# Two-layer trunk: attention heads, long convolution, pooling and gated feed-forward

A Trainium2 kernel in Tile, and a series of changes to it. Each change is traced through the code, then its result is given.

Two main threads, one for each half, walk the same list of weight tiles, and `schedule` interleaves them with helper threads while the code is traced. Weights arrive in fp32 `wraw` tiles by DMA, are split into fp16 high and low parts in `wspl` tiles, and each 128-row block of a product is three matmuls into a one-bank `ps` tile. After three plain pairs per half, `ffn_joint` handles both halves together with seven products for each 2x2 block, collected in the banks X, Y and Z. Activations, partial sums and residuals share the 70 slots of tag `g`. Tile derives the semaphores from the tracked accesses, and the tensor engine and the sync queue keep the order in which the code is written.

## The inputs

The reference program's inputs, by name, type and shape:

~~~text
x_prompt: float32 [1, 512, 1024]
x_sample: float32 [1, 512, 1024]
p_prompt: float32 [2, 1, 512, 256]
p_sample: float32 [2, 1, 512, 256]
norm_mix: float32 [2, 1024]
w_in: float32 [2, 1024, 3072]
ret_decay_fwd: float32 [2, 4]
ret_decay_bwd: float32 [2, 4]
ret_gn: float32 [2, 512]
hy_short_conv: float32 [2, 3, 768]
hy_w1: float32 [2, 33, 64]
hy_b1: float32 [2, 64]
hy_freq: float32 [2, 64]
hy_w2: float32 [2, 64, 64]
hy_b2: float32 [2, 64]
hy_w3: float32 [2, 64, 1024]
hy_bias: float32 [2, 2, 256]
pool_w: float32 [2, 4, 64, 64]
pool_scale: float32 [2, 256]
w_out: float32 [2, 1024, 1024]
norm_ffn: float32 [2, 1024]
ffn_w_up: float32 [2, 1024, 5632]
ffn_conv: float32 [2, 3, 2816]
ffn_w_down: float32 [2, 2816, 1024]
ple_w: float32 [2, 256, 1024]
ple_gate_w: float32 [2, 1024, 1024]
ple_norm: float32 [2, 1024]
norm_final: float32 [1024]
~~~

## The kernel

This version passes the check below. Parts that the changes do not touch are left out, as marked.

~~~python
from contextlib import ExitStack
import numpy as np
import concourse.bass as bass
import concourse.tile as tile
from concourse import mybir
from concourse._compat import with_exitstack
F32 = mybir.dt.float32
F16 = mybir.dt.float16
ACTF = mybir.ActivationFunctionType
ALU = mybir.AluOpType
PSUM = bass.MemoryType.PSUM
DRAM = bass.MemoryType.DRAM
T = 512
DM = 1024
NB = DM // 128
DEPTH = 2
HEADS = 4
DFF = 2816
NPAIR = DFF // 128
PARTS = [(0, 6), (6, 12), (12, 18), (18, 22)]
JOINT = 3
HYW = 256
EPS = 1e-6
WS = 64.0
QS = 8.0
PS = 8.0
VS = 4.0
MIXS = 16.0
FFS = 8.0
RS = 64.0
KS = 16384.0
LAG = 5
PLAIN = 3
LOOSE = {"fg": 2, "fu": 2, "o7": 1, "s7": 1, "q0": 1}
SOON = 100
GATED = 8
START = (5.0, 14.0, 3.0)
EARLY = "pl1"
FILTERS = (("r", 0), ("n", 0), ("i", 0), ("i", 1), ("r", 2), ("r", 3), ("i", 2), ("i", 3), ("r", 1))
LAT = {
    "cs": (0.9, 8.0),
    "h": (0.0, 8.0),
    "hb": (0.0, 13.0),
    "pool": (0.0, 15.0),
    "fold": (0.0, 7.0),
    "tok": (0.9, 4.0),
    "spec": (0, 14.0),
    "inv": (0, 11.0),
# ... lines 49 to 52 left out
    "x": (0, 3.0),
    "act": (0, 2.5),
    "xs": (0.0, 1.5),
    "e": (0.0, 3.0),
    "xf": (0.0, 4.0),
    "xfb": (0.0, 9.0),
    "tot": (7.0, 8.0),
    "rec": (2.0, 0.0),
    "recip": (8.5, 4.0),
    "pace": (0.0, 2.0),
    "sin": (14.0, 17.0),
}
AHEAD = 21.0
WBUFS = 9
RBUFS = 4
V_NMIX, V_NFFN, V_PLE, V_GN, V_HYC, V_FC, V_PSC, V_LGF, V_LGB, V_END = 0, 8, 16, 24, 28, 46, 112, 114, 118, 122
def tile_order():
    names = ["v00", "v01", "v10", "v11"]
    for h, more in enumerate((["hy0", "hy1", "hy2", "hy3"], ["hy4", "hy5", "pl0"], ["pl1"], [])):
        names += [f"q{h}", f"k{h}", f"g{h}"] + more
    names += [f"o{m}" for m in range(NB)]
    for j in range(PLAIN):
        names += [f"fg{j}", f"fu{j}"]
    tiles, steps = list(names), list(names)
    for j in range(PLAIN, NPAIR):
        tiles += [f"fg{j}", f"fu{j}"]
        seven = [f"f{j}.{q}" for q in range(7)]
        if j == PLAIN:
            steps += seven
        else:
            last = steps.pop(cut)
            steps[cut:cut] = [seven[0], last, seven[1], seven[2]]
            steps += seven[3:]
        cut = len(steps) - 1
        for t, (a, b) in enumerate(PARTS):
            if j == b - 1 and t < JOINT:
                tiles += [f"e{x}{t}_{i}" for i in range(NB // 2) for x in "ab"]
                for i in range(NB // 2 + 1):
                    now, old = ([f"e{t}_{k}.{q}" for q in range(7)] for k in (i, i - 1))
                    if i == 0:
                        steps += now[:5]
                    elif i < NB // 2:
                        steps += [now[0], old[5], now[1], now[2], old[6], now[3], now[4]]
                    else:
                        steps += old[5:]
            elif j == b - 1:
                ds = [f"d{t}_{m}" for m in range(NB)]
                tiles += ds
                steps += ds
    more = ["p0", "p1"] + [f"s{m}" for m in range(NB)]
    return tiles + more, steps + more
def step_time(name):
    if name[0] == "e":
        a, b = PARTS[int(name[1])]
        return 0.3225 * (b - a)
    if "." in name:
        return 2.58
    if name[0] == "d":
        a, b = PARTS[int(name[1])]
        return 1.29 * (b - a)
    return 10.3
TILES, STEPS = tile_order()
TILE_AT = {n: i for i, n in enumerate(TILES)}
STEP_AT = {n: i for i, n in enumerate(STEPS)}
NT, NS = len(TILES), len(STEPS)
class Trunk:
    def __init__(self, ctx, tc, io, dbg=None, depth=DEPTH):
        self.tc, self.nc, self.io, self.dbg, self.depth = tc, tc.nc, io, dbg or {}, depth
        pool = lambda name, bufs, **k: ctx.enter_context(tc.tile_pool(name=name, bufs=bufs, **k))
        self.cp = pool("const", 1)
        self.wr = pool("wraw", RBUFS)
        self.wp = pool("wsplit", WBUFS)
        self.gp = pool("gen", 70)
        self.pp = pool("pad", 4)
        self.dp = pool("decay", 2)
        self.sp = pool("stat", 12)
        self.ps = pool("psum", 8, space=PSUM)
        self.dr = pool("dram", 1, space=DRAM)
        self.wt = {}
        self.plan_weights()
    def g(self, shape=(128, T), dt=F32, name="g"):
        return self.gp.tile(list(shape), dt, tag="g", name=name)
    def bank(self, shape=(128, T), dt=F32, name="ps"):
        return self.ps.tile(list(shape), dt, tag="ps", name=name)
    def act(self, out, in_, func=ACTF.Copy, **k):
        return self.nc.scalar.activation(out=out, in_=in_, func=func, **k)
    def stt(self, out, in0, scalar, in1, op0=ALU.mult, op1=ALU.add):
        return self.nc.vector.scalar_tensor_tensor(out=out, in0=in0, scalar=scalar, in1=in1, op0=op0, op1=op1)
    def tt(self, out, in0, in1, op, eng=None):
        return (eng or self.nc.vector).tensor_tensor(out=out, in0=in0, in1=in1, op=op)
    def ts(self, out, in0, s1, s2=None, op0=ALU.mult, op1=None, eng=None):
        k = {} if op1 is None else {"op1": op1}
        return (eng or self.nc.vector).tensor_scalar(out=out, in0=in0, scalar1=s1, scalar2=s2, op0=op0, **k)
    def load(self, out, in_):
        self.nc.sync.dma_start(out=out, in_=in_)
    def store(self, out, in_):
        self.nc.scalar.dma_start(out=out, in_=in_)
    def split(self, hi, lo, src, scale=1.0, eng=None):
        self.act(hi, src, scale=scale)
        if isinstance(scale, float) and scale == 1.0:
            self.tt(lo, src, hi, ALU.subtract, eng)
        else:
            self.stt(lo, src, scale, hi, ALU.mult, ALU.subtract)
    def dump(self, name, ap):
        if name in self.dbg:
            self.nc.sync.dma_start(out=self.dbg[name], in_=ap)
# ... lines 159 to 182 left out
    def room(self):
        here = min(self.pos)
        self.live = [u for u in self.live if u >= here]
        return len(self.live) < WBUFS
    def prep(self, i):
        while self.wnext < self.need[i]:
            assert self.room()
            self.piece()
        k = i
        while k + 1 < len(self.at):
            frm = min(self.pos) if "." in STEPS[(k + 1) % NS] else i
            if self.at[k + 1] > self.at[frm] + AHEAD:
                break
            k += 1
        while self.wnext < self.need[k] and self.room():
            self.piece()
    def piece(self):
        p = self.pieces[self.wnext]
        if self.first is not None and self.wnext < GATED:
            with self.tc.issue_after(self.first.ins):
                p[0](*p[1:])
        else:
            p[0](*p[1:])
        self.wnext += 1
        self.load_raws()
    def wtile(self, l, last):
        self.live.append(l * NS + STEP_AT[last])
        return self.wp.tile([128, 2, 1024], F16, tag="wspl", name="wspl")
    def width(self, name):
        if name[0] not in "de":
            return 1024
        a, b = PARTS[int(name[1 if name[0] == "d" else 2])]
        return (b - a) * 128
    def raw_names(self, j):
        return ("fg" + j[1:], "fu" + j[1:]) if j[0] == "f" else ("ea" + j[1:], "eb" + j[1:])
    def load_raws(self, ahead=RBUFS):
        while self.lnext < min(self.freed + ahead, len(self.raws)):
            l, name = self.raws[self.lnext]
            n = self.width(name)
            raw = self.wr.tile([128, 1024], F32, tag="wraw", name="wraw")
            self.load(raw[:, :n], self.io["w"][l * NT + TILE_AT[name]][:, :n])
            self.rawt[l, name] = raw
            self.lnext += 1
    def piece_tile(self, l, name):
        n = self.width(name)
        raw = self.rawt.pop((l, name))
        spl = self.wtile(l, name)
        if 2 <= self.wnext < GATED:
            self.act(raw[:, :n], raw[:, :n], scale=WS)
            self.split(spl[:, 0, :n], spl[:, 1, :n], raw[:, :n], 1.0, self.nc.gpsimd)
        else:
            self.split(spl[:, 0, :n], spl[:, 1, :n], raw[:, :n], WS)
        self.wt[l, name] = spl
        self.freed += 1
    def piece_pair(self, l, j, k):
        names, gq = self.raw_names(j), self.nc.gpsimd
        g, u = (self.rawt[l, n] for n in names)
        n = self.width(names[0]) // 2
        a11, a12, a21, a22 = g[:, 0:n], g[:, n:2 * n], u[:, 0:n], u[:, n:2 * n]
        if k == 2:
            self.tt(a22, a21, a22, ALU.add, gq)
            self.tt(a21, a11, a21, ALU.subtract, gq)
        elif k == 3:
            self.tt(a11, a22, a11, ALU.subtract, gq)
            self.tt(a12, a12, a11, ALU.subtract, gq)
        src, qs = ((g, (0, 2)), (a22, (6,)), (u, (5, 1)), (g, (3, 4)))[k]
        w, c = self.wtile(l, f"{j}.{(2, 6, 5, 4)[k]}"), len(qs) * n
        self.split(w[:, 0, 0:c], w[:, 1, 0:c], src[:, 0:c], WS)
        for i, q in enumerate(qs):
            self.wt[l, f"{j}.{q}"] = w[:, :, i * n:(i + 1) * n]
        if k == 3:
            self.freed += 2
            for n in names:
                del self.rawt[l, n]
    def weight(self, l, name, *ss):
        i = l * NS + STEP_AT[name]
        for s in ss:
            self.pos[s] = i
        self.prep(i)
        return self.wt[l, name]
    def mm3(self, out, w, xs, n=8, order=None):
        order = list(order or range(n))
        wv = w[:, :, 0:n * 128].rearrange("p l (k f) -> p l k f", k=n)
        for i, kb in enumerate(order):
            first, last = i == 0, i == len(order) - 1
            x = xs[kb]
            self.nc.tensor.matmul(out, wv[:, 0, kb, :], x[:, 0], start=first, stop=False)
            self.nc.tensor.matmul(out, wv[:, 0, kb, :], x[:, 1], start=False, stop=False)
            self.nc.tensor.matmul(out, wv[:, 1, kb, :], x[:, 0], start=False, stop=last)
    def pass3(self, out, lh, ll, rh, rl, first, last):
        self.nc.tensor.matmul(out, lh, rh, start=first, stop=False)
        self.nc.tensor.matmul(out, lh, rl, start=False, stop=False)
        self.nc.tensor.matmul(out, ll, rh, start=False, stop=last)
    def rsqrt(self, src, n, scale):
        st = lambda nm: self.sp.tile([128, 16], F32, tag="st", name=nm)[:, :n]
        t, y = st("t"), st("y")
        self.ts(t, src, scale, EPS, ALU.mult, ALU.add)
        self.tt(y, t, self.mhalf[:, :n], ALU.pow, self.nc.gpsimd)
        return y
    def sumsq(self, acc, x, scale=1.0, eng=None):
        sq = self.g(name="sq")
        self.act(sq, x, ACTF.Square, scale=scale)
        if acc is None:
            return sq
        new = self.g(name="acc")
        self.tt(new, acc, sq, ALU.add, eng)
        return new
    def load_first(self):
        nc, cp, io = self.nc, self.cp, self.io
        self.ident = cp.tile([128, 128], F32, name="ident")
        self.ident16 = cp.tile([128, 128], F16, name="ident16")
        self.ones = cp.tile([128, 128], F32, name="ones")
        nc.vector.memset(self.ones, 1.0)
        self.mhalf = cp.tile([128, 4], F32, name="mhalf")
        nc.vector.memset(self.mhalf, -0.5)
        self.load(self.ident, io["ident"])
        nc.vector.tensor_copy(self.ident16, self.ident)
        self.identr = cp.tile([128, 128], F16, name="identr")
        self.ts(self.identr, self.ident, 1.0 / RS)
        self.vec = [cp.tile([128, V_END], F32, name=f"vec{l}") for l in range(self.depth)]
        self.load(self.vec[0], io["vec"][0])
        self.rope = cp.tile([128, 2, T], F32, name="rope")
    def consts(self):
        nc, cp, io = self.nc, self.cp, self.io
        self.fcw, self.hcw, self.pscale, self.gns = [], [], [], []
        for l in range(1, self.depth):
            self.load(self.vec[l], io["vec"][l])
        for l in range(self.depth):
            v = self.vec[l]
            f = cp.tile([128, 108], F32, name=f"scaled{l}")
            self.ts(f[:, 0:18], v[:, V_HYC:V_HYC + 18], 1.0 / WS)
            self.ts(f[:, 18:84], v[:, V_FC:V_FC + 66], 1.0 / WS)
            self.ts(f[:, 84:86], v[:, V_PSC:V_PSC + 2], MIXS)
            self.ts(f[:, 86:90], v[:, V_GN:V_GN + 4], MIXS / (PS * VS))
            self.hcw.append(f[:, 0:18])
            self.fcw.append(f[:, 18:84])
            self.pscale.append(f[:, 84:86])
            self.gns.append(f[:, 86:90])
        self.nfin = cp.tile([128, NB], F32, name="nfin")
        self.load(self.nfin, io["nfin"])
        self.ddec = self.dr.tile([self.depth, HEADS, 128, 896], F32, name="ddec")
        self.ksp = self.dr.tile([9, 128, T], F32, name="ksp")
        self.xsp = self.dr.tile([2, NB, 128, T], F32, name="xsp")
    def log_sigmoid(self, out, x, n):
        st = lambda nm: self.sp.tile([128, 16], F32, tag="st", name=nm)[:, :n]
        ax, y, s, z, p = st("ax"), st("yy"), st("ss"), st("zz"), st("pp")
        self.ts(ax, x, -1.0)
        self.tt(ax, ax, x, ALU.min)
        self.act(y, ax, ACTF.Exp)
        self.ts(z, y, 2.0, None, ALU.add)
        self.nc.vector.reciprocal(out=z, in_=z)
        self.tt(s, y, z, ALU.mult)
        self.tt(z, s, s, ALU.mult)
        nc_ = [2.0 / (2 * k + 1) for k in range(9)]
        self.ts(p, z, nc_[8], nc_[7], ALU.mult, ALU.add)
        for k in range(6, -1, -1):
            self.tt(p, p, z, ALU.mult)
# ... lines 340 to 343 left out
    def decay_thread(self, l, ev):
# ... lines 345 to 349 left out
        lg = self.cp.tile([128, 8], F32, name=f"lg{l}")
# ... lines 351 to 375 left out
    def filter_thread(self, l, ev):
# ... lines 377 to 408 left out
        S = [self.g([128, 2, HYW], name=f"fs{j}") for j in range(4)]
        D = [self.g([128, 2, HYW], name=f"fd{j}") for j in range(4)]
# ... lines 411 to 454 left out
        S = D = tot = X = dst = None
# ... lines 456 to 493 left out
    def take_filters(self, kh):
        self.kr = [kh["r", k] for k in range(4)]
        self.kd = [kh["i", k] for k in range(4)]
        self.kn = kh["n", 0]
    def conv3(self, p, w, j, n):
        c = self.g(name="conv")
        self.act(c, p, ACTF.Copy, scale=w[:, n + j:n + j + 1])
        self.stt(c[:, 1:T], p[:, 0:T - 1], w[:, j:j + 1], c[:, 1:T])
        self.stt(c[:, 0:T - 1], p[:, 1:T], w[:, 2 * n + j:2 * n + j + 1], c[:, 0:T - 1])
        return c
    def fold(self, c):
        ab = self.g([128, 2, 256], name="ab")
        self.tt(ab[:, 0], c[:, 0:256], c[:, 511:255:-1], ALU.add)
        self.tt(ab[:, 1], c[:, 0:256], c[:, 511:255:-1], ALU.subtract)
        s = self.g([128, 2, 2, 256], F16, name="abs")
        self.split(s[:, 0], s[:, 1], ab)
        return s
# ... lines 511 to 567 left out
    def load_dft(self, l):
# ... lines 569 to 579 left out
        for i in range(4):
            f = self.g([128, 2, 2, 256], F16, name="inv")
            self.load(f, self.io["dft_i"][i])
            self.inv.append(f)
    def pooling(self, p, b, rc):
        nc = self.nc
        gq = nc.gpsimd
        pad = lambda nm: self.pp.tile([128, 528], F32, tag="pad", name=nm)
        u = pad("pu")
        gq.memset(u[:, 0:8], 0.0)
        gq.memset(u[:, 520:528], 0.0)
        self.act(u[:, 8:520], p, scale=1.0 / WS)
        w2 = pad("pw2")
        self.tt(w2[:, 1:528], u[:, 0:527], u[:, 1:528], ALU.add, gq)
        w4 = pad("pw4")
        self.tt(w4[:, 2:527], w2[:, 1:526], w2[:, 3:528], ALU.add, gq)
        lo, hi = w2, w4
        if b == 1:
            w8 = pad("pw8")
            self.tt(w8[:, 4:525], w4[:, 2:523], w4[:, 6:527], ALU.add, gq)
            self.tt(w2[64:128, 8:520], w8[64:128, 4:516], w8[64:128, 12:524], ALU.add, gq)
            lo, hi = w8, w2
        m = self.g(name="pm")
        self.tt(m[0:64, :], lo[0:64, 8:520], rc[0:64, :], ALU.mult, gq)
        self.tt(m[64:128, :], hi[64:128, 8:520], rc[64:128, :], ALU.mult, gq)
        self.tt(m, m, u[:, 8:520], ALU.subtract, gq)
        return m
    def rotate(self, p):
        sw = self.g(name="sw")
        self.act(sw[0:64, :], p[64:128, :])
        self.act(sw[64:128, :], p[0:64, :])
        t = self.g(name="rt")
        self.tt(t, p, self.rope[:, 0], ALU.mult)
        self.tt(sw, sw, self.rope[:, 1], ALU.mult, self.nc.gpsimd)
        self.tt(t, t, sw, ALU.add, self.nc.gpsimd)
        r = self.g([128, 2, T], F16, name="qk")
        self.split(r[:, 0], r[:, 1], t)
        return r
    def values(self, l, hf, h, s, tp, out):
        wa, wb = self.weight(l, f"v{hf}0", s), self.weight(l, f"v{hf}1", s)
        wv = [w.rearrange("p l (k f) -> p l k f", k=4) for w in (wa, wb)]
        p = self.bank([128, 2, 256], name="vp")
        for i in range(2):
            tok = slice((tp * 2 + i) * 128, (tp * 2 + i + 1) * 128)
            for kb in range(8):
                w = wv[kb // 4]
                self.pass3(p[:, i], h[kb][:, 0, tok], h[kb][:, 1, tok], w[:, 0, kb % 4], w[:, 1, kb % 4], kb == 0, kb == 7)
        pv = p.rearrange("p i (h e) -> p (i h) e", h=2)
        mu = self.sp.tile([128, 16], F32, tag="st", name="mu")[:, 0:4]
        self.nc.vector.tensor_reduce(out=mu, in_=pv, axis=mybir.AxisListType.X, op=ALU.add)
        self.ts(mu, mu, -VS / (WS * 128))
        t = self.g([128, 4, 128], name="vc")
        self.stt(t, pv, VS / WS, mu.rearrange("p (a o) -> p a o", o=1).to_broadcast([128, 4, 128]), ALU.mult, ALU.add)
        v = self.g([128, 2, 4, 128], F16, name="v")
        self.split(v[:, 0], v[:, 1], t)
        out.append(v)
    def norm_steps(self, acc, scale, out):
        nc = self.nc
        with self.tc.high_priority(offset=SOON):
            cs = self.bank(name="cs")
            for b in range(4):
                nc.tensor.matmul(cs[:, b:b + 1], acc[:, b * 128:(b + 1) * 128], self.ones[:, 0:1], start=True, stop=True)
            r = self.rsqrt(cs[:, 0:4], 4, scale)
            rr = self.sp.tile([128, 2, 4], F16, tag="st", name="rr2")
            self.ts(rr[:, 0], r, RS)
            self.stt(rr[:, 1], r, RS, rr[:, 0], ALU.mult, ALU.subtract)
        yield LAT["cs"]
        rb = self.bank(name="rb")
        for b in range(4):
            for i in range(2):
                nc.tensor.matmul(rb[:, b * 128:(b + 1) * 128], rr[:, i, b:b + 1].to_broadcast([128, 128]), self.identr,
                                 start=i == 0, stop=i == 1)
        out.append(rb)
        yield 0.44, 0.0
    def h_steps(self, s, x, acc, gain, h, keep=None):
        out = []
        self.threads[s].urgent = True
        yield from self.norm_steps(acc, 1.0 / DM, out)
        with self.tc.high_priority(offset=SOON):
            for m in range(NB):
                t = self.g(name="hn")
                self.stt(t, x[m], gain[:, m:m + 1], out[0], ALU.mult, ALU.mult)
# ... lines 662 to 671 left out
    def pool_thread(self, l, b, m, u, pw, mix, ev):
        yield LAT["pool"]
        q = self.bank(name="pq")
        self.nc.tensor.matmul(q, pw, m, start=True, stop=True)
        out = self.g([128, 2, T], F16, name="mixp")
        self.split(out[:, 0], out[:, 1], q, self.pscale[l][:, b:b + 1])
        mix[6 + b] = out
        yield 0.86, 2.0
        ev.set()
# ... lines 681 to 710 left out
    def head_thread(self, l, hd, qk, v, sg, dec, mix, ev):
        yield LAT["qk"]
        pt = []
        for kb in range(4):
            p = self.bank(name="sc")
            kk = slice(kb * 128, (kb + 1) * 128)
            k, q = qk["k"], qk["q"]
            self.pass3(p, k[:, 0, kk], k[:, 1, kk], q[:, 0], q[:, 1], True, True)
            t = self.g(name="st")
            self.stt(t, p, PS / (QS * QS * 128.0 ** 0.5), dec[:, (3 - kb) * 128:(3 - kb) * 128 + T], ALU.mult, ALU.mult)
            s = self.g([128, 2, T], F16, name="pt")
            self.split(s[:, 0], s[:, 1], t)
            pt.append(s)
        yield LAT["pt"]
        p = self.bank(name="ov")
        for kb in range(4):
            vt = v[hd // 2][kb // 2]
            j = (kb % 2) * 2 + hd % 2
            self.pass3(p, vt[:, 0, j], vt[:, 1, j], pt[kb][:, 0], pt[kb][:, 1], kb == 0, kb == 3)
        sq = self.g(name="sq")
        self.act(sq, p, ACTF.Square, scale=1.0 / (PS * VS))
        t = self.g(name="rr")
        self.stt(t, p, self.gns[l][:, hd:hd + 1], sg, ALU.mult, ALU.mult)
        yield LAT["ov"]
        out = []
        yield from self.norm_steps(sq, 1.0 / 128, out)
        self.tt(t, t, out[0], ALU.mult)
        mx = self.g([128, 2, T], F16, name="mixr")
        self.split(mx[:, 0], mx[:, 1], t)
        mix[hd] = mx
        yield LAT["mixr"]
        ev.set()
    def main_thread(self, s):
# ... lines 744 to 746 left out
        acc = None
        for m in range(NB):
            t = self.g(name="x")
            nc.sync.dma_start(out=t, in_=io["x"][s, m])
            x.append(t)
        yield 0.0, 0.0
        for m in range(NB):
            acc = self.sumsq(acc, x[m])
        yield 0.0, 0.0
        for l in range(self.depth):
            vec = self.vec[l]
            h = []
            yield from self.h_steps(s, x, acc, vec[:, V_NMIX:V_NMIX + NB], h)
            x = None
            if s == 0 and l > 0:
                yield [self.ffn[l - 1].over]
            hw = self.hcw[l]
            mix = [None] * NB
            done = []
            hy, hev = [], [Event() for _ in range(6)]
            v = []
            for name in TILES[:TILE_AT["o0"]]:
                if name[0] == "v":
                    if name[2] == "0":
                        v.append([])
                        for tp in range(2):
                            self.values(l, int(name[1]), h, s, tp, v[-1])
                            yield 5.2, 0.0
                    continue
                if name == EARLY and s == 0 and l + 1 < self.depth:
                    self.spawn(self.filter_thread(l + 1, self.khat_ev[l + 1]))
                p = self._proj(l, name, h, s)
                if name[:2] == "hy":
                    if name == "hy0" and s == 0:
                        self.load_dft(l)
                    j = int(name[2])
                    hy.append(self.conv3(p, hw, j, 6))
                    yield 5.15, 0.0
                    hev[j].set(self.clock + 3.0)
                    if j == 0:
                        done.append(Event())
                        self.spawn(self.hyena_thread(l, hy, hev, mix, done[-1]))
                elif name[:2] == "pl":
                    b = int(name[2])
                    if b == 0:
                        pw = self.g(name="poolw")
                        self.load(pw[:, 0:256], io["poolw"][l])
                    rc = self.g(name="rc")
                    self.load(rc, io["rcnt"][b])
                    m = self.pooling(p, b, rc)
                    yield 5.15, 0.0
                    done.append(Event())
                    self.spawn(self.pool_thread(l, b, m, None, pw[:, b * 128:(b + 1) * 128], mix, done[-1]))
                elif name[0] == "q":
                    qk = {"q": self.rotate(p)}
                    yield 5.15, 0.0
                elif name[0] == "k":
                    qk["k"] = self.rotate(p)
                    yield 5.15, 0.0
                else:
                    hd = int(name[1])
                    sg = self.g(name="sg")
                    self.act(sg, p, ACTF.Sigmoid, scale=1.0 / WS)
                    self.stt(sg, p, 1.0 / WS, sg, ALU.mult, ALU.mult)
                    if hd == 0:
                        yield [self.decay_ev[l]]
                    dec = self.dp.tile([128, 896], F32, tag="dec", name="dec")
                    nc.sync.dma_start(out=dec, in_=self.ddec[l, hd])
                    yield 5.15, 0.0
                    done.append(Event())
                    self.spawn(self.head_thread(l, hd, qk, v, sg, dec, mix, done[-1]))
            h = None
            yield done
            src = io["x"] if l == 0 else self.xsp
            x = []
            acc = None
            for m in range(NB):
                t = self.g(name="x")
                self.load(t, src[s, m])
                p = self._proj(l, f"o{m}", mix, s)
                self.stt(t, p, 1.0 / (WS * MIXS), t)
                acc = self.sumsq(acc, t)
                x.append(t)
                me.urgent = m == 7
                yield 5.15, (0.0 if m < 7 else LAT["x"][1])
            mix = None
            h = []
            f = self.ffn[l]
            yield from self.h_steps(s, x, acc, vec[:, V_NFFN:V_NFFN + NB], h, f.hn[s])
            f.h[s], f.x[s] = h, x
            if s == 1:
                self.ffn_sums(f)
            for j in range(PLAIN):
                c = self.conv3(self._proj(l, f"fg{j}", h, s), self.fcw[l], j, NPAIR)
                self.act(c, c, ACTF.Gelu_apprx_tanh)
                yield 5.15, 0.0
                self.gated(f, s, c, self._proj(l, f"fu{j}", h, s))
# ... lines 844 to 917 left out
        def part(t):
            at = self.g([128, 2, T], F16, name="at")
            self.split(at[:, 0], at[:, 1], t)
            return at
# ... lines 922 to 946 left out
    def ffn_sums(self, f):
        (a, b), gq = f.hn, self.nc.gpsimd
        f.sums = [[], [], [], []]
        def part(i, t):
            o = self.g([128, 2, T], F16, name="hs")
            self.split(o[:, 0], o[:, 1], t)
            f.sums[i].append(o)
        for k in range(4):
            self.tt(a[k], b[k], a[k], ALU.subtract, gq if k % 2 else None)
            part(0, a[k])
        for k in range(4):
            self.tt(b[k], b[k + 4], b[k], ALU.subtract, gq)
            self.tt(b[k + 4], b[k + 4], a[k], ALU.subtract)
            part(1, b[k + 4])
        for k in range(4):
            part(2, b[k])
        for k in range(4):
            self.tt(a[k + 4], a[k + 4], b[k + 4], ALU.subtract, gq)
            part(3, a[k + 4])
        f.hn = None
    def down(self, l, t, m, s, acts, x):
        p = self._proj(l, f"d{t}_{m}", acts, s, n=len(acts))
        self.stt(x[m], p, 1.0 / (WS * FFS), x[m])
    def ffn_joint(self, l, f):
        nc, fcw = self.nc, self.fcw[l]
        b11, b21, b22 = f.h[0][0:4], f.h[0][4:8], f.h[1][4:8]
        t1, t2, t3, t4 = f.sums
        f.h = f.sums = None
        right = (b11, t1, b21, t2, b22, t3, t4)
        state = {}
        first = STEP_AT[f"f{PLAIN}.0"]
        end = STEP_AT[f"d{len(PARTS) - 1}_0"]
        for name in STEPS[first:end]:
            j, q = name.split(".")
            q = int(q)
            w = self.weight(l, name, 0, 1)
            st = state.setdefault(j, {})
            if q in (0, 1, 2):
                st["XYZ"[q]] = self.bank(name=name[0] + "xyz"[q])
            p = st["XYZXYXX"[q]]
            if name[0] == "e":
                t, i = int(j[1]), int(j[3])
                xs = [f.right[q][e] for e in range(PARTS[t][0] // 2, PARTS[t][1] // 2)]
                self.product(p, w, xs, q < 3)
                s, m = ((0, 0), (1, 1), (0, 0), (1, 0), (1, 0), (1, 1), (0, 1))[q]
                x = f.x[s][2 * i + m]
                self.stt(x, p, 1.0 / (WS * FFS), x)
                if q in (2, 4):
                    del st["Z" if q == 2 else "Y"]
                if q == 6:
                    del state[j]
                if i == NB // 2 - 1:
                    for e in range(PARTS[t][0] // 2, PARTS[t][1] // 2):
                        del f.right[q][e]
                st = p = xs = x = None
                yield step_time(name), 0.0
                continue
            key, j = j, int(j[1:])
            self.product(p, w, right[q], q < 3)
            if q == 0:
                st["r1"] = self.g(name="r1")
                self.act(st["r1"], p)
            elif q == 1:
                st["r5"] = self.g(name="r5")
                self.act(st["r5"], p)
            elif q == 2:
                self.tt(st["r1"], p, st["r1"], ALU.add)
                st["c0"] = self.conv3(st.pop("r1"), fcw, j, NPAIR)
                self.act(st["c0"], st["c0"], ACTF.Gelu_apprx_tanh)
                del st["Z"]
            elif q == 3:
                st["r2"] = self.g(name="r2")
                self.act(st["r2"], p)
            elif q == 4:
                self.tt(st["r2"], p, st["r2"], ALU.add)
                st["c1"] = self.conv3(st.pop("r2"), fcw, j, NPAIR)
                self.act(st["c1"], st["c1"], ACTF.Gelu_apprx_tanh)
                del st["Y"]
            elif q == 5:
                self.tt(st["r5"], p, st["r5"], ALU.add)
                self.gated(f, 1, st.pop("c1"), st.pop("r5"))
            else:
# ... lines 1029 to 1031 left out
            yield 2.58, 0.0
    def product(self, out, w, xs, first):
        n = len(xs)
        for kb in range(n):
            wh, wl = (w[:, i, kb * 128:(kb + 1) * 128] for i in range(2))
            mm = lambda a, b, start=False, stop=False: self.nc.tensor.matmul(
                out, a, b, start=start, stop=stop, skip_group_check=not first)
            mm(wh, xs[kb][:, 0], start=first and kb == 0)
            mm(wh, xs[kb][:, 1])
            mm(wl, xs[kb][:, 0], stop=kb == n - 1)
    def ple_thread(self, e, acc, vec, ev):
        yield LAT["e"]
        out = []
        yield from self.norm_steps(acc, 1.0 / DM, out)
        for m in range(NB):
            self.stt(e[m], e[m], vec[:, V_PLE + m:V_PLE + m + 1], out[0], ALU.mult, ALU.mult)
        yield 0.0, 1.0
        ev.set()
    def spawn(self, gen):
        t = Thread(gen, len(self.threads))
        t.ready = self.clock
        self.threads.append(t)
        return t
    def schedule(self, mains):
        for t in mains:
            t.main = True
        while True:
# ... lines 1059 to 1062 left out
            for t in live:
                if t.wait is not None:
                    if any(e.time is None for e in t.wait):
                        continue
                    t.ready = max([t.ready] + [e.time for e in t.wait])
                    t.wait = None
                lag = LAG + LOOSE.get(STEPS[self.pos[0] % NS][:2], 0)
                if t is mains[0] and not mains[1].over and self.pos[0] - self.pos[1] >= lag:
                    continue
                able.append(t)
            now = [t for t in able if t.ready <= self.clock + 0.05]
            if not now:
                first = min(t.ready for t in able)
                now = [t for t in able if t.ready <= first + 0.05]
            now.sort(key=lambda t: (t.main and not t.urgent, t.at))
            t = now[0]
            self.clock = max(self.clock, t.ready)
            t.step(self)
    def _proj(self, l, nm, h, s, n=8):
        p = self.bank(name=nm)
        self.mm3(p, self.weight(l, nm, s), h, n=n)
        return p
    def run(self):
# ... lines 1086 to 1089 left out
        self.khat_ev = [Event() for _ in range(self.depth)]
        self.ffn = [Ffn() for _ in range(self.depth)]
        a = self.spawn(self.main_thread(0))
        b = self.spawn(self.main_thread(1))
        self.load_first()
        a.step(self)
        a.step(self)
        self.load_raws(2)
        f = self.spawn(self.filter_thread(0, self.khat_ev[0]))
        f.step(self)
        b.step(self)
        self.load_raws()
        self.load(self.rope, self.io["rope"])
        self.consts()
        self.piece()
        self.piece()
        for _ in range(3):
            a.step(self)
        b.step(self)
        self.clock = 0.0
        a.ready, b.ready, f.ready = START
        b.urgent = True
        for l in range(self.depth):
            self.spawn(self.decay_thread(l, self.decay_ev[l])).ready = 25.0 + 400.0 * l
        self.schedule([a, b])
class Ffn:
    def __init__(self):
        self.h, self.x, self.hn, self.sums = [None, None], [None, None], [[], []], None
        self.acts, self.done = [[], []], Event()
        self.count, self.wide, self.right = [0, 0], {}, [{} for _ in range(7)]
        self.over = Event()
class Event:
    def __init__(self):
        self.time = None
        self.owner = None
    def set(self, time=None):
        self.time = Thread.now if time is None else time
class Thread:
    now = 0.0
    def __init__(self, gen, at):
        self.gen, self.at, self.ready, self.wait, self.over, self.main = gen, at, 0.0, None, False, False
        self.urgent = False
    def step(self, k):
        Thread.now = max(self.ready, k.clock)
        try:
            r = next(self.gen)
        except StopIteration:
            self.over = True
            return
        if isinstance(r, list):
            self.wait = list(r)
        else:
            k.clock += r[0]
            self.ready = k.clock + r[1]
@with_exitstack
def trunk_kernel(ctx: ExitStack, tc: tile.TileContext, io, dbg=None, depth=DEPTH):
    k = Trunk(ctx, tc, io, dbg, depth)
    with tc.manual_schedule(engines={mybir.EngineType.PE, mybir.EngineType.SP}):
        k.run()
def _parts(a):
    hi = a.astype(np.float16)
    lo = (a - hi.astype(np.float64)).astype(np.float16)
    return hi, lo
# ... lines 1153 to 1223 left out
    def put(l, name, m):
        k = m.shape[0] // 128
        v = m.reshape(k, 128, m.shape[1]).transpose(1, 0, 2).reshape(128, -1)
        w[l, TILE_AT[name], :, :v.shape[1]] = v
# ... lines 1228 to 1283 left out
def kernel(**inputs):
# ... lines 1285 to 1288 left out
    for name, v in pack(inputs).items():
        arrays[f"in_{name}"] = v
        io[name] = nc.dram_tensor(f"in_{name}", v.shape, mybir.dt.from_np(v.dtype), kind="ExternalInput").ap()
    io["y"] = nc.dram_tensor("out_y", (2, NB, 128, T), F32, kind="ExternalOutput").ap()
# ... lines 1293 to 1298 left out
~~~

## The check

Each version is built for the chip and then run in the instruction-level simulator with its race detector on. The run must end, and the outputs must be finite and agree with the reference within bounds. A version can fail by a data race (a PSUM bank conflict among them), a semaphore race, a deadlock, NaN or inf, wrong values, a read of memory that it has not written, or a refusal by the build. The simulator fills memory that was never written with NaN and refuses most reads of bytes that still belong to an earlier tile. Tile gives a tile its slot at its first write; tiles of one tag take their slots in the order in which the code first writes them, while other ready work may be reordered; a deadlock over slots is found when the kernel is built.

## Change 1, to the kernel above

~~~diff
--- before.py
+++ after.py
@@ -66,6 +66,12 @@
 WBUFS = 9
 RBUFS = 4
 V_NMIX, V_NFFN, V_PLE, V_GN, V_HYC, V_FC, V_PSC, V_LGF, V_LGB, V_END = 0, 8, 16, 24, 28, 46, 112, 114, 118, 122
+def lace(pairs):
+    out = []
+    for a, b in zip(pairs, pairs[1:] + [None]):
+        out += [f"{a}.{q}" for q in ((0, 1, 2) if a == pairs[0] else ())] + [f"{a}.3", f"{a}.4"]
+        out += [f"{b}.0", f"{a}.5", f"{b}.1", f"{b}.2", f"{a}.6"] if b else [f"{a}.5", f"{a}.6"]
+    return out
 def tile_order():
     names = ["v00", "v01", "v10", "v11"]
     for h, more in enumerate((["hy0", "hy1", "hy2", "hy3"], ["hy4", "hy5", "pl0"], ["pl1"], [])):
@@ -74,31 +80,20 @@
     for j in range(PLAIN):
         names += [f"fg{j}", f"fu{j}"]
     tiles, steps = list(names), list(names)
+    pairs = []
     for j in range(PLAIN, NPAIR):
         tiles += [f"fg{j}", f"fu{j}"]
-        seven = [f"f{j}.{q}" for q in range(7)]
-        if j == PLAIN:
-            steps += seven
-        else:
-            last = steps.pop(cut)
-            steps[cut:cut] = [seven[0], last, seven[1], seven[2]]
-            steps += seven[3:]
-        cut = len(steps) - 1
+        pairs.append(f"f{j}")
         for t, (a, b) in enumerate(PARTS):
-            if j == b - 1 and t < JOINT:
-                tiles += [f"e{x}{t}_{i}" for i in range(NB // 2) for x in "ab"]
-                for i in range(NB // 2 + 1):
-                    now, old = ([f"e{t}_{k}.{q}" for q in range(7)] for k in (i, i - 1))
-                    if i == 0:
-                        steps += now[:5]
-                    elif i < NB // 2:
-                        steps += [now[0], old[5], now[1], now[2], old[6], now[3], now[4]]
-                    else:
-                        steps += old[5:]
-            elif j == b - 1:
-                ds = [f"d{t}_{m}" for m in range(NB)]
-                tiles += ds
-                steps += ds
+            if j == b and t < JOINT:
+                down = [f"e{t}_{i}" for i in range(NB // 2)]
+                tiles += [f"e{x}{d[1:]}" for d in down for x in "ab"]
+                pairs += down if t < JOINT - 1 else down[:-1]
+    pairs.append(f"e{JOINT - 1}_{NB // 2 - 1}")
+    steps += lace(pairs)
+    last = [f"d{len(PARTS) - 1}_{m}" for m in range(NB)]
+    tiles += last
+    steps += last
     more = ["p0", "p1"] + [f"s{m}" for m in range(NB)]
     return tiles + more, steps + more
 def step_time(name):
@@ -122,7 +117,7 @@
         self.cp = pool("const", 1)
         self.wr = pool("wraw", RBUFS)
         self.wp = pool("wsplit", WBUFS)
-        self.gp = pool("gen", 70)
+        self.gp = pool("gen", 72)
         self.pp = pool("pad", 4)
         self.dp = pool("decay", 2)
         self.sp = pool("stat", 12)
@@ -235,7 +230,7 @@
         self.wt[l, name] = spl
         self.freed += 1
     def piece_pair(self, l, j, k):
-        names, gq = self.raw_names(j), self.nc.gpsimd
+        names, gq = self.raw_names(j), None if j == f"f{PLAIN}" else self.nc.gpsimd
         g, u = (self.rawt[l, n] for n in names)
         n = self.width(names[0]) // 2
         a11, a12, a21, a22 = g[:, 0:n], g[:, n:2 * n], u[:, 0:n], u[:, n:2 * n]
@@ -983,14 +978,20 @@
             st = state.setdefault(j, {})
             if q in (0, 1, 2):
                 st["XYZ"[q]] = self.bank(name=name[0] + "xyz"[q])
+            last = name == STEPS[end - 1]
+            if last:
+                st["X"] = self.bank(name="ew")
             p = st["XYZXYXX"[q]]
             if name[0] == "e":
                 t, i = int(j[1]), int(j[3])
                 xs = [f.right[q][e] for e in range(PARTS[t][0] // 2, PARTS[t][1] // 2)]
-                self.product(p, w, xs, q < 3)
+                self.product(p, w, xs, q < 3 or last)
                 s, m = ((0, 0), (1, 1), (0, 0), (1, 0), (1, 0), (1, 1), (0, 1))[q]
                 x = f.x[s][2 * i + m]
                 self.stt(x, p, 1.0 / (WS * FFS), x)
+                if q == 5 and STEPS[end - 1] == f"{j}.6":
+                    x = f.x[0][2 * i + 1]
+                    self.stt(x, p, 1.0 / (WS * FFS), x)
                 if q in (2, 4):
                     del st["Z" if q == 2 else "Y"]
                 if q == 6:
~~~

The change builds the joint steps with `lace`, moves the last `e2` step group behind the gate and up steps, gives its final product its own bank, and enlarges `gen` to 72. Two things are to be checked: whether every `f.right` entry is written before its `e` step and kept until its last, and whether `X` and `ew` together add each product exactly once to `f.x`.

`lace` emits `f5.6` before `f6.3`, and `e0_0.0` after `f6.4`. In the same way `f11.6` precedes `e1_0.0` and `f17.6` precedes `e2_0.0`. Entries 0 to 2, 3 to 5 and 6 to 8 stem from pairs up to 5, 11 and 17, so each is complete before its `e` step. `del f.right[q][e]` stands under `if i == NB // 2 - 1:`, which for part 2 is `e2_3`, the last group.

At `e2_3.5` bank `X` holds products 0, 3 and 5; it is added to `f.x[1][7]` and, by the new lines, to `f.x[0][7]`. At `e2_3.6` `last` makes `first` True, so `ew` starts clean and brings product 6 alone to `f.x[0][7]`. The old `X` brought the same four, once each.

For slots, 16 `x`, 12 `h`, 16 `hs` and 21 entries make 65. At `f20.2` three `at`, two `c0`, `r1` and `r5` make 72. At `f20.4` `c1` waits, but `f21.0` does not need it, and its matmuls are the last readers of four `b11` tiles.

Verdict: it passes the check.

Result: the version passed the check.

## Change 2, on top of change 1

~~~diff
--- before.py
+++ after.py
@@ -117,7 +117,7 @@
         self.cp = pool("const", 1)
         self.wr = pool("wraw", RBUFS)
         self.wp = pool("wsplit", WBUFS)
-        self.gp = pool("gen", 72)
+        self.gp = pool("gen", 70)
         self.pp = pool("pad", 4)
         self.dp = pool("decay", 2)
         self.sp = pool("stat", 12)
~~~

The change lowers the slot count of the `gen` pool from 72 to 70, with the laced step order kept. Two things are to be checked: whether 70 slots cover the `g` tiles live while `f.right` of part 2 is kept for `e2_3`, and whether each first write that waits for a slot waits only on releases that can be reached before it.

At `f19.4` `conv3` makes `c1`. Live `g` tiles by then are 16 in `f.x`, 12 `h` (`b11`, `b21`, `b22`), 16 `hs`, 7 times 3 entries of `f.right` kept for `e2_3`, and two `at` of pair 18 for the `d3` steps: 67. With `c0`, `r5` and `r2` of pair 19 that is 70, so `c1` is the 71st tile.

None of the releases can come first. `r2` is read by the activation that first writes `c1`. `r5` is consumed together with `c1` in `self.gated(f, 1, st.pop("c1"), st.pop("r5"))`. `c0` is consumed at `f19.6`, whose `at` stands behind `c1` in the tag's order.

`r1` of pair 20 stands behind `c1` too, so its `X` bank is not read, and `f20.3`, which accumulates there, stops the in-order tensor engine. Beyond it lie `f21.0` to `f21.6`, the last readers of `h` and `hs`, and `e2_3` and the `d3` steps, which are the last readers of the 21 entries and `at` and still write `x`. The 9 `wspl` and 4 `wraw` slots fill behind them. The circle is closed.

Verdict: it deadlocks.

Result: the version deadlocked.

~~~text
DeadlockException: Deadlock detected!
Tile conv_8966 (needed by I-8967, InstActivation from kernel.py::133) is waiting for a slot of tag 'g' of pool 'gen' (bufs=70); all of that tag's slots are held by at_7423, at_7427, at_7887, at_7891, at_7895, at_7954, at_7958, at_8089, at_8093, at_8168, at_8172, at_8176, at_8235, at_8239, at_8370, at_8374, at_8449, at_8453, at_8457, at_8516, at_8520, at_8591, at_8641, conv_8912, h_4893, h_4898, h_4903, h_4908, h_4913, h_4918, h_4923, h_4928, h_5200, h_5205, h_5210, h_5215, hs_5323, hs_5327, hs_5331, hs_5335, hs_5340, hs_5345, hs_5350, hs_5355, hs_5358, hs_5361, hs_5364, hs_5367, hs_5371, hs_53 [cut]
[cut]
~~~

## Change 3, on top of change 1

This one passes the check and is taken as given; some later changes start from it.

~~~diff
--- before.py
+++ after.py
@@ -230,7 +230,7 @@
         self.wt[l, name] = spl
         self.freed += 1
     def piece_pair(self, l, j, k):
-        names, gq = self.raw_names(j), None if j == f"f{PLAIN}" else self.nc.gpsimd
+        names, gq = self.raw_names(j), self.nc.gpsimd
         g, u = (self.rawt[l, n] for n in names)
         n = self.width(names[0]) // 2
         a11, a12, a21, a22 = g[:, 0:n], g[:, n:2 * n], u[:, 0:n], u[:, n:2 * n]
@@ -271,7 +271,7 @@
     def rsqrt(self, src, n, scale):
         st = lambda nm: self.sp.tile([128, 16], F32, tag="st", name=nm)[:, :n]
         t, y = st("t"), st("y")
-        self.ts(t, src, scale, EPS, ALU.mult, ALU.add)
+        self.stat = self.ts(t, src, scale, EPS, ALU.mult, ALU.add)
         self.tt(y, t, self.mhalf[:, :n], ALU.pow, self.nc.gpsimd)
         return y
     def sumsq(self, acc, x, scale=1.0, eng=None):
@@ -296,7 +296,10 @@
         self.ts(self.identr, self.ident, 1.0 / RS)
         self.vec = [cp.tile([128, V_END], F32, name=f"vec{l}") for l in range(self.depth)]
         self.load(self.vec[0], io["vec"][0])
-        self.rope = cp.tile([128, 2, T], F32, name="rope")
+    def load_rope(self):
+        self.rope = [self.g(name="rope") for _ in range(2)]
+        for i, t in enumerate(self.rope):
+            self.load(t, self.io["rope"][:, i])
     def consts(self):
         nc, cp, io = self.nc, self.cp, self.io
         self.fcw, self.hcw, self.pscale, self.gns = [], [], [], []
@@ -604,21 +607,34 @@
         self.act(sw[0:64, :], p[64:128, :])
         self.act(sw[64:128, :], p[0:64, :])
         t = self.g(name="rt")
-        self.tt(t, p, self.rope[:, 0], ALU.mult)
-        self.tt(sw, sw, self.rope[:, 1], ALU.mult, self.nc.gpsimd)
+        self.tt(t, p, self.rope[0], ALU.mult)
+        self.tt(sw, sw, self.rope[1], ALU.mult, self.nc.gpsimd)
         self.tt(t, t, sw, ALU.add, self.nc.gpsimd)
         r = self.g([128, 2, T], F16, name="qk")
         self.split(r[:, 0], r[:, 1], t)
         return r
-    def values(self, l, hf, h, s, tp, out):
-        wa, wb = self.weight(l, f"v{hf}0", s), self.weight(l, f"v{hf}1", s)
-        wv = [w.rearrange("p l (k f) -> p l k f", k=4) for w in (wa, wb)]
-        p = self.bank([128, 2, 256], name="vp")
-        for i in range(2):
-            tok = slice((tp * 2 + i) * 128, (tp * 2 + i + 1) * 128)
-            for kb in range(8):
-                w = wv[kb // 4]
-                self.pass3(p[:, i], h[kb][:, 0, tok], h[kb][:, 1, tok], w[:, 0, kb % 4], w[:, 1, kb % 4], kb == 0, kb == 7)
+    def values_early(self, l, h, s):
+        wv = [self.weight(l, f"v0{i}", s).rearrange("p l (k f) -> p l k f", k=4) for i in range(2)]
+        ps = [self.bank([128, 2, 256], name="vp") for _ in range(2)]
+        for kb in range(8):
+            wh, wl = (wv[kb // 4][:, i, kb % 4] for i in range(2))
+            for t in range(4):
+                hh, hl = (h[kb][:, i, t * 128:(t + 1) * 128] for i in range(2))
+                mm = lambda a, b, **k: self.nc.tensor.matmul(ps[t // 2][:, t % 2], a, b, skip_group_check=True, **k)
+                mm(hh, wh, start=kb == 0 and t % 2 == 0, stop=False)
+                mm(hh, wl, start=False, stop=False)
+                mm(hl, wh, start=False, stop=kb == 7)
+        return ps
+    def values(self, l, hf, h, s, tp, out, p=None):
+        if p is None:
+            wa, wb = self.weight(l, f"v{hf}0", s), self.weight(l, f"v{hf}1", s)
+            wv = [w.rearrange("p l (k f) -> p l k f", k=4) for w in (wa, wb)]
+            p = self.bank([128, 2, 256], name="vp")
+            for i in range(2):
+                tok = slice((tp * 2 + i) * 128, (tp * 2 + i + 1) * 128)
+                for kb in range(8):
+                    w = wv[kb // 4]
+                    self.pass3(p[:, i], h[kb][:, 0, tok], h[kb][:, 1, tok], w[:, 0, kb % 4], w[:, 1, kb % 4], kb == 0, kb == 7)
         pv = p.rearrange("p i (h e) -> p (i h) e", h=2)
         mu = self.sp.tile([128, 16], F32, tag="st", name="mu")[:, 0:4]
         self.nc.vector.tensor_reduce(out=mu, in_=pv, axis=mybir.AxisListType.X, op=ALU.add)
@@ -764,10 +780,14 @@
                 if name[0] == "v":
                     if name[2] == "0":
                         v.append([])
+                        ps = self.values_early(l, h, s) if name == "v00" else [None, None]
                         for tp in range(2):
-                            self.values(l, int(name[1]), h, s, tp, v[-1])
-                            yield 5.2, 0.0
+                            self.values(l, int(name[1]), h, s, tp, v[-1], ps.pop(0))
+                            if ps or name != "v00":
+                                yield (10.4 if name == "v00" else 5.2), 0.0
                     continue
+                if name == "q0" and s == 0 and l > 0:
+                    self.load_rope()
                 if name == EARLY and s == 0 and l + 1 < self.depth:
                     self.spawn(self.filter_thread(l + 1, self.khat_ev[l + 1]))
                 p = self._proj(l, name, h, s)
@@ -811,6 +831,8 @@
                     done.append(Event())
                     self.spawn(self.head_thread(l, hd, qk, v, sg, dec, mix, done[-1]))
             h = None
+            if s == 1:
+                self.rope = None
             yield done
             src = io["x"] if l == 0 else self.xsp
             x = []
@@ -1100,11 +1122,13 @@
         f.step(self)
         b.step(self)
         self.load_raws()
-        self.load(self.rope, self.io["rope"])
+        self.load_rope()
         self.consts()
         self.piece()
-        self.piece()
-        for _ in range(3):
+        a.step(self)
+        with self.tc.issue_after(self.stat.ins):
+            self.piece()
+        for _ in range(2):
             a.step(self)
         b.step(self)
         self.clock = 0.0
~~~

## Change 4, on top of change 3

~~~diff
--- before.py
+++ after.py
@@ -222,15 +222,11 @@
         n = self.width(name)
         raw = self.rawt.pop((l, name))
         spl = self.wtile(l, name)
-        if 2 <= self.wnext < GATED:
-            self.act(raw[:, :n], raw[:, :n], scale=WS)
-            self.split(spl[:, 0, :n], spl[:, 1, :n], raw[:, :n], 1.0, self.nc.gpsimd)
-        else:
-            self.split(spl[:, 0, :n], spl[:, 1, :n], raw[:, :n], WS)
+        self.split(spl[:, 0, :n], spl[:, 1, :n], raw[:, :n], WS)
         self.wt[l, name] = spl
         self.freed += 1
     def piece_pair(self, l, j, k):
-        names, gq = self.raw_names(j), self.nc.gpsimd
+        names, gq = self.raw_names(j), None if j == f"f{PLAIN}" else self.nc.gpsimd
         g, u = (self.rawt[l, n] for n in names)
         n = self.width(names[0]) // 2
         a11, a12, a21, a22 = g[:, 0:n], g[:, n:2 * n], u[:, 0:n], u[:, n:2 * n]
~~~

The change makes `piece_tile` always split with scale `WS`, its `lo` half on the Vector engine, and moves the pair sums of `f{PLAIN}` there too. Two things are to be checked: whether gating pieces on `self.first` blocks no work that it needs, and whether `piece_pair` still reads each in-place sum in `g` and `u` at its intended value.

With scale 64.0 `split` takes its `stt` branch: `hi` is the activation's fp16 value of 64 times the source, and `lo` is the difference on Vector. The former path scaled `raw` by the same power of two first, so both halves keep their values. `piece` gates under `if self.first is not None and self.wnext < GATED:`, so `self.first` was traced earlier, as was everything that it reads. The added edges run only from later instructions to it, and only on its own engine. `self.load_raws()` follows the piece, so a DMA that waits for the held `wraw` slot stands behind every DMA that `self.first` can need. At most eight gated pieces fit in nine `wspl` slots and take no `g` slot, so no circle arises.

In `piece_pair`, `gq` of None makes `tt` choose Vector. Calls k 0 and k 1 read `a11`, `a12` and `a22` before any sum. At k 2 `a22` takes its sum before `a21` changes; at k 3 `a11` changes before `a12` uses it. Tile tracks these reads and writes, so every sum keeps its intended operands.

Verdict: it passes the check.

Result: the version passed the check.

## Change 5, on top of change 1

~~~diff
--- before.py
+++ after.py
@@ -296,7 +296,10 @@
         self.ts(self.identr, self.ident, 1.0 / RS)
         self.vec = [cp.tile([128, V_END], F32, name=f"vec{l}") for l in range(self.depth)]
         self.load(self.vec[0], io["vec"][0])
-        self.rope = cp.tile([128, 2, T], F32, name="rope")
+    def load_rope(self):
+        self.rope = [self.g(name="rope") for _ in range(2)]
+        for i, t in enumerate(self.rope):
+            self.load(t, self.io["rope"][:, i])
     def consts(self):
         nc, cp, io = self.nc, self.cp, self.io
         self.fcw, self.hcw, self.pscale, self.gns = [], [], [], []
@@ -604,8 +607,8 @@
         self.act(sw[0:64, :], p[64:128, :])
         self.act(sw[64:128, :], p[0:64, :])
         t = self.g(name="rt")
-        self.tt(t, p, self.rope[:, 0], ALU.mult)
-        self.tt(sw, sw, self.rope[:, 1], ALU.mult, self.nc.gpsimd)
+        self.tt(t, p, self.rope[0], ALU.mult)
+        self.tt(sw, sw, self.rope[1], ALU.mult, self.nc.gpsimd)
         self.tt(t, t, sw, ALU.add, self.nc.gpsimd)
         r = self.g([128, 2, T], F16, name="qk")
         self.split(r[:, 0], r[:, 1], t)
@@ -1100,7 +1103,7 @@
         f.step(self)
         b.step(self)
         self.load_raws()
-        self.load(self.rope, self.io["rope"])
+        self.load_rope()
         self.consts()
         self.piece()
         self.piece()
~~~

The change replaces the constant `rope` tile with two `gen` tiles, loaded once by `load_rope` and referenced for the rest of the run. Two things are to be checked: whether the remaining `gen` slots cover the live `g` tiles throughout `ffn_joint`, and whether `rope[0]` and `rope[1]` hold the same values as the old slices at every `rotate` in both layers.

`load_rope` is called once, in `run`, while `rotate` in layer 1 still reads `self.rope[0]` and `self.rope[1]`. A slot returns only after all accessors of its tile, so through layer 0's `ffn_joint` two of the 72 slots are taken and 70 remain. At `f19.4` 16 `x`, 12 `h`, 16 `hs`, 21 entries of `f.right` for `e2_3` and two `at` of pair 18 make 67; `c0`, `r5` and `r2` of pair 19 fill 70. `c1` finds no slot.

`r2` is read by the activation that first writes `c1`, `r5` goes into `gated` with `c1`, and the `at` that consumes `c0` is first written after `c1`. `r1` of pair 20 is behind it as well, so its `X` is not read and `f20.3` stops the in-order tensor engine. `f21.0` to `f21.6`, `e2_3`, `d3` and the layer 1 projections that `rotate` reads all lie beyond, so `rope` is not released either: a deadlock.

`self.io["rope"][:, i]` is the slice that `self.rope[:, i]` held, and nothing overwrites it, so the values are right.

Verdict: it deadlocks.

Result: the version deadlocked.

~~~text
DeadlockException: Deadlock detected!
Tile conv_8968 (needed by I-8969, InstActivation from kernel.py::133) is waiting for a slot of tag 'g' of pool 'gen' (bufs=72); all of that tag's slots are held by at_7425, at_7429, at_7889, at_7893, at_7897, at_7956, at_7960, at_8091, at_8095, at_8170, at_8174, at_8178, at_8237, at_8241, at_8372, at_8376, at_8451, at_8455, at_8459, at_8518, at_8522, at_8593, at_8643, conv_8914, h_4895, h_4900, h_4905, h_4910, h_4915, h_4920, h_4925, h_4930, h_5202, h_5207, h_5212, h_5217, hs_5325, hs_5329, hs_5333, hs_5337, hs_5342, hs_5347, hs_5352, hs_5357, hs_5360, hs_5363, hs_5366, hs_5369, hs_5373, hs_53 [cut]
[cut]
~~~

## Change 6, on top of change 3

~~~diff
--- before.py
+++ after.py
@@ -222,15 +222,11 @@
         n = self.width(name)
         raw = self.rawt.pop((l, name))
         spl = self.wtile(l, name)
-        if 2 <= self.wnext < GATED:
-            self.act(raw[:, :n], raw[:, :n], scale=WS)
-            self.split(spl[:, 0, :n], spl[:, 1, :n], raw[:, :n], 1.0, self.nc.gpsimd)
-        else:
-            self.split(spl[:, 0, :n], spl[:, 1, :n], raw[:, :n], WS)
+        self.split(spl[:, 0, :n], spl[:, 1, :n], raw[:, :n], WS)
         self.wt[l, name] = spl
         self.freed += 1
     def piece_pair(self, l, j, k):
-        names, gq = self.raw_names(j), self.nc.gpsimd
+        names, gq = self.raw_names(j), None if j == f"f{PLAIN}" else self.nc.gpsimd
         g, u = (self.rawt[l, n] for n in names)
         n = self.width(names[0]) // 2
         a11, a12, a21, a22 = g[:, 0:n], g[:, n:2 * n], u[:, 0:n], u[:, n:2 * n]
@@ -831,8 +827,6 @@
                     done.append(Event())
                     self.spawn(self.head_thread(l, hd, qk, v, sg, dec, mix, done[-1]))
             h = None
-            if s == 1:
-                self.rope = None
             yield done
             src = io["x"] if l == 0 else self.xsp
             x = []
~~~

The change splits all `piece_tile` weights with scale `WS`, moves the pair sums of `f{PLAIN}` to the Vector engine, and drops the clearing of `self.rope`. Two things are to be checked: whether the `gen` slots suffice while the first layer's `rope` tiles stay referenced until `load_rope` replaces them, and whether gating pieces on `self.first` holds up nothing that it depends on.

Layer 0's `rope` tiles are last read by the multiplies of `rotate` for `k3`. In the version it starts from, `self.rope` is None from the end of half 1's loop until `load_rope` at `q0` of layer 1, so no `rotate` lies in that interval, and the diff adds none. A release depends on a tile's accessors, not on a Python name, so both slots return before `ffn_joint`. There 16 `x`, 12 `h`, 16 `hs`, 21 entries, three `at`, two `c0`, `r1` and `r5` fill 72 at `f20.2`, none of them `rope`. The new pair exists while the old list is still bound, but a tile takes its slot at its first write, here the DMA.

A gated `piece_tile` now ends in a Vector `stt`. The gate needs `self.first` to be set, so that instruction and its inputs were traced earlier, and any edge points back to it. A raw load that waits for a gated piece's `wraw` slot is traced after that piece, so no DMA that `self.first` needs is queued behind it. The pair sums of `f3` keep their calls and order; only `gq` selects Vector.

Verdict: it passes the check.

Result: the version passed the check.
